# A change to a kernel

A Trainium2 kernel in Tile. Each change is traced through the code before it is run; then its result is given, and at the end why.

## The inputs

From the reference program:

~~~python
D_MODEL = 2048
BATCH = 1
SEQ = 256
DEPTH = 1
DEC_BATCH = 8
DEC_SEQ = 1
PAST_LEN = 2048
PAGE_SIZE = 128
HGRN_WIDTH = D_MODEL // 2
HGRN_HEAD_DIM = 128
HGRN_HEADS = HGRN_WIDTH // HGRN_HEAD_DIM
HGRN_CHUNK = 16
S5_WIDTH = D_MODEL - HGRN_WIDTH
S5_GROUP = 16
S5_GROUPS = S5_WIDTH // S5_GROUP
S5_STATE = 64
FFN_HIDDEN = -(-8 * D_MODEL // (3 * 256)) * 256
IN_PROJ_WIDTH = 4 * HGRN_WIDTH + S5_WIDTH + 2 * D_MODEL
RMS_EPS = 1e-6
kernel_name = 'hgrn2_s5_gated_hybrid_step'
_drawn_inputs = setup_inputs
def setup_inputs(seed: int = 0) -> dict:
    key = jax.random.key(seed)
    ks = jax.random.split(key, 26)
    nrm = jax.random.normal
    L, D, hw, sw = DEPTH, D_MODEL, HGRN_WIDTH, S5_WIDTH
    G, N, P = S5_GROUPS, S5_STATE, S5_GROUP
    inp = {}
    inp['x_prompt'] = nrm(ks[0], (BATCH, SEQ, D), jnp.float32)
    inp['x_sample'] = nrm(ks[1], (DEC_BATCH, DEC_SEQ, D), jnp.float32)
    inp['state_hgrn'] = 0.3 * nrm(ks[2], (L, DEC_BATCH, HGRN_HEADS, HGRN_HEAD_DIM, HGRN_HEAD_DIM), jnp.float32)
    inp['state_s5_re'] = 0.1 * nrm(ks[3], (L, DEC_BATCH, G, N), jnp.float32)
    inp['state_s5_im'] = 0.1 * nrm(ks[4], (L, DEC_BATCH, G, N), jnp.float32)
    inp['lb_logits'] = 0.1 * nrm(ks[5], (L + 1, hw), jnp.float32)
    inp['norm1_g'] = 1.0 + 0.02 * nrm(ks[6], (L, D), jnp.float32)
    inp['w_in'] = nrm(ks[7], (L, D, IN_PROJ_WIDTH), jnp.float32) * D ** -0.5
    inp['hgrn_norm_g'] = 1.0 + 0.02 * nrm(ks[8], (L, hw), jnp.float32)
    inp['s5_lam_re'] = -0.5 + 0.01 * nrm(ks[9], (L, G, N), jnp.float32)
    inp['s5_lam_im'] = (math.pi * jnp.arange(N, dtype=jnp.float32))[None, None, :] + 0.01 * nrm(ks[10], (L, G, N), jnp.float32)
    inp['s5_log_dt'] = jax.random.uniform(ks[11], (L, G), jnp.float32, math.log(1e-3), math.log(1e-1))
    inp['s5_B_re'] = nrm(ks[12], (L, G, N, P), jnp.float32) * (2 * P) ** -0.5
    inp['s5_B_im'] = nrm(ks[13], (L, G, N, P), jnp.float32) * (2 * P) ** -0.5
    inp['s5_C_re'] = nrm(ks[14], (L, G, P, N), jnp.float32) * N ** -0.5
    inp['s5_C_im'] = nrm(ks[15], (L, G, P, N), jnp.float32) * N ** -0.5
    inp['s5_D'] = nrm(ks[16], (L, sw), jnp.float32)
    inp['w_s5_glu'] = nrm(ks[17], (L, sw, 2 * sw), jnp.float32) * sw ** -0.5
    inp['w_proj_a'] = nrm(ks[18], (L, hw, D), jnp.float32) * hw ** -0.5
    inp['w_proj_b'] = nrm(ks[19], (L, sw, D), jnp.float32) * sw ** -0.5
    inp['w_out'] = nrm(ks[20], (L, D, D), jnp.float32) * D ** -0.5
    inp['norm2_g'] = 1.0 + 0.02 * nrm(ks[21], (L, D), jnp.float32)
    inp['w_ffn_up'] = nrm(ks[22], (L, D, 2 * FFN_HIDDEN), jnp.float32) * D ** -0.5
    inp['w_ffn_down'] = nrm(ks[23], (L, FFN_HIDDEN, D), jnp.float32) * FFN_HIDDEN ** -0.5
    inp['final_norm_g'] = 1.0 + 0.02 * nrm(ks[24], (D,), jnp.float32)
    return inp
def setup_inputs(seed=0):
    import zlib
    import numpy as np
    out = dict(_drawn_inputs(seed))
    spreads = {}
    factors = {'hgrn_norm_g': 8.0,
     's5_lam_re': 4.736,
     's5_C_re': 2.929,
     's5_C_im': 2.877,
     'norm2_g': 3.941,
     'final_norm_g': 2.819}
    for name, (base, spread) in spreads.items():
        noise = np.random.default_rng([zlib.crc32(name.encode()), seed]).standard_normal(out[name].shape)
        drawn = base * np.exp(spread * noise) if base else spread * noise
        out[name] = jnp.asarray(drawn.astype(out[name].dtype))
    for name, factor in factors.items():
        out[name] = (out[name] * factor).astype(out[name].dtype)
    return out
~~~

## The kernel

This version passes the check below. Parts that the changes do not touch are left out, as marked.

~~~python
import math
from contextlib import ExitStack
import concourse.bass as bass
import concourse.tile as tile
from concourse import mybir
from concourse._compat import with_exitstack
from concourse.masks import make_identity
F32 = mybir.dt.float32
F32R = mybir.dt.float32r
I32 = mybir.dt.int32
AF = mybir.ActivationFunctionType
ALU = mybir.AluOpType
MUL, ADD, SUB = ALU.mult, ALU.add, ALU.subtract
PSUM = bass.MemoryType.PSUM
DRAM = bass.MemoryType.DRAM
P = 128
D = 2048
NP = 256
NS = 8
NT = NP + NS
KD = D // P
HW = 1024
FF = 5632
NFF = FF // P
EPS = 1e-6
UK = 4
UN = 256
DEBUG = True
NRAW = 4
NSPL = 3
LATE = 130.0
SLACK = 0.0
AHEAD = 2500.0
AHEAD_S5 = 2500.0
PA = 7
TURN = "u0 u1 h0 u2 u3 h1 b0 h2 b1 h3 b2 b3 b4 b5 b6 b7".split()
def bc(ap, axis, n):
    shape = list(ap.shape)
    shape.insert(axis, n)
    return ap.unsqueeze(axis).broadcast_to(shape)
@with_exitstack
def hybrid_step(ctx: ExitStack, tc: tile.TileContext, x_prompt, x_sample, state_hgrn, state_s5_re,
# ... lines 43 to 47 left out
    PE, V, S, G = nc.tensor, nc.vector, nc.scalar, nc.gpsimd
    ctx.enter_context(tc.manual_schedule())
    clk = {"pe": 0.0, "v": 0.0, "a": 0.0, "g": 0.0, "q": 0.0}
    st = {"dma": 0, "split": 0, "mm": 0, "slot": 0, "cur": None, "table": None}
    wrote, read, rings, who = {}, {}, {}, {}
    def name_of(ap):
        t = ap.tensor
        n = t.name
        if n not in who:
            who[n] = None
            tag, meta = getattr(t, "tag", None), getattr(t, "tag_meta", None)
            bufs = getattr(meta, "bufs", None)
            if tag and bufs:
                ring = rings.setdefault(str(tag), [])
                ring.append(n)
# ... lines 63 to 66 left out
    def run(e, ns, out, ins, late=0.0):
# ... lines 68 to 70 left out
        for n in names:
            if not (e == "pe" and who[n] == "pe"):
                t = max(t, wrote.get(n, 0.0) + LATE)
        if who[o] != e:
# ... lines 75 to 85 left out
    def size(ap):
        n = 1
        for d in ap.shape[1:]:
            n *= d
        return n
    def tt(out, a, b, op):
        V.tensor_tensor(out, a, b, op=op)
        return run("v", 70 + 1.04 * size(out), out, (a, b))
    def stt(out, a, s, b, op0, op1):
        V.scalar_tensor_tensor(out, a, s, b, op0=op0, op1=op1)
        return run("v", 70 + 1.04 * size(out), out, (a, s, b))
    def ts(out, a, s1, s2=None, op0=MUL, op1=None):
        if op1 is None:
            V.tensor_scalar(out, a, s1, s2, op0=op0)
        else:
            V.tensor_scalar(out, a, s1, s2, op0=op0, op1=op1)
        return run("v", 70 + 0.6 * size(out), out, (a, s1, s2))
    def vcopy(out, a):
        V.tensor_copy(out, a)
        return run("v", 70 + 0.8 * size(out), out, (a,))
    def scan(out, a, b):
        V.tensor_tensor_scan(out, a, b, 0.0, op0=MUL, op1=ADD)
        return run("v", 70 + 1.04 * size(out), out, (a, b))
    def where(out, m, a):
        V.copy_predicated(out, m, a)
        return run("v", 70 + 1.04 * size(out), out, (out, m, a))
    def act(out, a, f=AF.Copy, **kw):
        S.activation(out, a, f, **kw)
        ns = 94 + 0.84 * size(out)
        if f not in (AF.Copy, AF.Square) and f != st["table"]:
            st["table"] = f
            ns += 1283
        return run("a", ns, out, (a, kw.get("scale"), kw.get("bias")))
    def mm(out, lhsT, rhs, start, stop):
        PE.matmul(out, lhsT, rhs, start=start, stop=stop)
        m = lhsT.shape[-1]
        run("pe", max(24, 0.4 * size(rhs)) if m <= 32 else max(214, 1.7 * size(rhs)), out, (lhsT, rhs))
    def tp(out, a, idn):
        PE.transpose(out, a, idn)
        run("pe", 109, out, (a, idn))
    def gdma(out, a):
        G.dma_start(out, a)
        run("g", 1000, out, (a,), 2500)
    const = ctx.enter_context(tc.tile_pool(name="const", bufs=1))
    wraw_p = ctx.enter_context(tc.tile_pool(name="wraw", bufs=NRAW))
    whi_p = ctx.enter_context(tc.tile_pool(name="whi", bufs=NSPL))
    wlo_p = ctx.enter_context(tc.tile_pool(name="wlo", bufs=NSPL))
    xa = ctx.enter_context(tc.tile_pool(name="xa", bufs=1))
    dram = ctx.enter_context(tc.tile_pool(name="dram", bufs=1, space=DRAM))
    accp = ctx.enter_context(tc.tile_pool(name="acc", bufs=2, space=PSUM))
    psp = ctx.enter_context(tc.tile_pool(name="ps", bufs=1, space=PSUM))
    free = [0, 1, 2, 3]
    class Bank:
        def __init__(self):
            self.k = free.pop(0)
            self.t = psp.tile([P, 512], F32, tag=f"ps{self.k}", name=f"ps{self.k}")
        def done(self):
            free.append(self.k)
    def banks(n):
        return [Bank() for _ in range(n)]
    wl = []
    def wlist(w, k, cols):
        for c in cols:
            k0 = 0
            while k0 < k:
                n = min(UK, k - k0)
                wl.append(w[k0 * P:(k0 + n) * P, c:c + UN].rearrange("(c p) n -> p c n", p=P))
                k0 += n
# ... lines 154 to 172 left out
    def load_to(n):
        while st["dma"] < min(n, len(wl)):
            i = st["dma"]
            k = wl[i].shape[1]
            t = wraw_p.tile([P, UK, UN], F32, tag="raw", name="raw")
            nc.sync.dma_start(t[:, :k], wl[i])
            run("q", 350 * k, t, (), 2000)
            raws[i] = (t, k)
            st["dma"] += 1
    def split_to(n):
        while st["split"] < min(n, len(wl)):
            i = st["split"]
            t, k = raws.pop(i)
            hi = whi_p.tile([P, UK, UN], F32R, tag="hi", name="hi")
            lo = wlo_p.tile([P, UK, UN], F32R, tag="lo", name="lo")
            act(hi[:, :k], t[:, :k])
            tt(lo[:, :k], t[:, :k], hi[:, :k].bitcast(F32), SUB)
            his[i] = (hi, lo, k)
            st["split"] += 1
    tasks, evacs = [], []
    class Side:
        def __init__(self, gen, ahead=0.0):
            self.gen, self.ahead, self.at = gen, ahead, 0
            self.dep = self.done = 0.0
        def due(self):
            return self.at <= st["slot"] and self.dep <= clk["pe"] + SLACK
        def step(self):
            st["cur"], was = self, self.done
# ... lines 201 to 206 left out
            if n:
                self.dep = self.done
                if self.done == was:
                    self.at = st["slot"] + 1
            return True
    def Task(gen, ahead=AHEAD):
        tasks.append(Side(gen, ahead))
    def push_evac(r):
        if hasattr(r, "send"):
            evacs.append(Side(r))
    def evac_step(force=False):
        if not evacs or not (force or evacs[0].due()):
            return False
        if not evacs[0].step():
            evacs.pop(0)
        return True
    def flush():
        while evac_step(True):
            pass
    class X:
        def __init__(self, hi, lo, ready=0):
            self.hi, self.lo, self.ready, self.when = hi, lo, ready, {}
        def split(self, a, b, src, scale=None, eng=None):
            act(self.hi[:, a:b], src)
            yield 1
            self.upto(b, tt(self.lo[:, a:b], src, self.hi[:, a:b].bitcast(F32), SUB))
        def upto(self, b, when):
            for c in range(self.ready, b):
                self.when[c] = when
            self.ready = b
    def advance(hurry=False):
        st["slot"] += 1
        while evac_step():
            pass
        for t in list(tasks):
            while (hurry or t.due()) and (hurry or max(clk["v"], clk["a"]) <= clk["pe"] + t.ahead):
                if not t.step():
                    tasks.remove(t)
                    break
                if hurry:
                    break
    def run_until(cond):
        n = 0
        if DEBUG and not cond():
            import traceback
            print("hurry at", st["slot"], {k: round(v / 1e3) for k, v in clk.items()}, traceback.extract_stack()[-2].lineno)
        while not cond():
            advance(True)
            n += 1
            assert n < 5000, "the side tasks don't move"
    def finish_tasks():
        run_until(lambda: not tasks)
    def gemm(x, k, evac):
        acc = accp.tile([P, 2, 512], F32, tag="acc", name="acc")
        k0 = 0
        while k0 < k:
            i = st["mm"]
            load_to(i + NRAW + NSPL - 1)
            split_to(i + NSPL)
            advance_evacs()
            hi, lo, n = his.pop(i)
            while x.ready < k0 + n:
                if not evac_step(True):
                    run_until(lambda: evacs or x.ready >= k0 + n)
            t = max([wrote[name_of(w)] for w in (hi, lo)] + [x.when[k0 + n - 1]]) + LATE
            if k0 == 0:
                t = max(t, read.get(name_of(acc), 0.0))
            clk["pe"] = max(clk["pe"], t)
            for j in range(2):
                o = acc[:, j, :NT]
                for q in range(n):
                    s = slice(P * j, P * j + P)
                    PE.matmul(o, hi[:, q, s], x.hi[:, k0 + q], start=(k0 + q == 0), stop=False)
                    PE.matmul(o, hi[:, q, s], x.lo[:, k0 + q], start=False, stop=False)
                    PE.matmul(o, lo[:, q, s], x.hi[:, k0 + q], start=False, stop=(k0 + q == k - 1))
                clk["pe"] += 339 * n
                for w in (hi, lo):
                    read[name_of(w)] = clk["pe"]
                wrote[name_of(acc)] = clk["pe"]
                advance()
            k0 += n
            st["mm"] += 1
        st["ended"] = (evac, acc[:, :, :NT])
    def advance_evacs():
        if "ended" in st:
            evac, acc = st.pop("ended")
            push_evac(evac(acc))
    def drain():
        advance_evacs()
        flush()
    def flat(t):
        return t.rearrange("p a c -> p (a c)")
    ident = const.tile([P, P], F32, name="ident")
    make_identity(nc, ident)
    ones = const.tile([P, P], F32, name="ones")
    V.memset(ones, 1.0)
    epst = const.tile([P, 1], F32, name="epst")
    V.memset(epst, EPS)
    warm = const.tile([P, 1], F32, name="warm")
    act(warm, epst, AF.Sqrt)
    gvec = const.tile([P, 80], F32, name="gvec")
    lbt = const.tile([P, 8], F32, name="lbt")
    omlb = const.tile([P, 8], F32, name="omlb")
    sgb_d = dram.tile([8, P, 2, NT], F32, name="sgb_d")
    is_d = dram.tile([4, NS, 2 * P], F32, name="is_d")
    u_d = [dram.tile([2, 4, P, 72], F32, name=f"u_d{p}") for p in range(4)]
    h = X(xa.tile([P, KD, NT], F32R, tag="xh", name="h_hi"), xa.tile([P, KD, NT], F32R, tag="xl", name="h_lo"))
    def rsqrt_small(out, v, t):
        act(out, v, AF.Sqrt)
        V.reciprocal(out, out)
        tt(t, out, out, MUL)
        tt(t, t, v, MUL)
        ts(t, t, -0.5, 1.5, MUL, ADD)
        tt(out, out, t, MUL)
    blocks = [(0, P, x_prompt[0, 0:P]), (P, P, x_prompt[0, P:NP]), (NP, NS, x_sample[:, 0])]
    mix = ctx.enter_context(ExitStack())
    mixp = mix.enter_context(tc.tile_pool(name="mix", bufs=1))
    u_de = mixp.tile([P, 8, 4, 72], F32, name="u_de")
    oaf = mixp.tile([P, 8, NT], F32, name="oaf")
    startx = ctx.enter_context(ExitStack())
    sp = startx.enter_context(tc.tile_pool(name="start", bufs=1))
    xb = []
    for o, n, src in blocks:
        xb.append(sp.tile([n, D], F32, name=f"x{o}"))
    for b in (2, 0, 1):
        for q in range(2):
            nc.sync.dma_start(xb[b][:, q * 1024:(q + 1) * 1024], blocks[b][2][:, q * 1024:(q + 1) * 1024])
    gn = sp.tile([80, P], F32, name="gn")
    r0 = 0
    for a, n in ((norm1_g[0], 16), (norm2_g[0], 16), (final_norm_g, 16), (hgrn_norm_g[0], 8), (s5_D[0], 8)):
        nc.scalar.dma_start(gn[r0:r0 + n], a.rearrange("(c p) -> c p", p=P))
        r0 += n
    nc.scalar.dma_start(gn[64:80], lb_logits.rearrange("a (c p) -> (a c) p", p=P))
    load_to(NRAW)
    pg, = banks(1)
    tp(pg.t[:, :80], gn, ident[:80, :80])
    vcopy(gvec, pg.t[:, :80])
    pg.done()
    ss = sp.tile([P, 4], F32, name="ss")
    ss2 = sp.tile([P, 4], F32, name="ss2")
    V.memset(ss, 0.5)
    V.memset(ss2, 0.5)
    sq = sp.tile([P, 1024], F32, name="sq")
    sq2 = sp.tile([P, 1024], F32, name="sq2")
    for b in (2, 0, 1):
        n = blocks[b][1]
        act(sq[:n], xb[b][:, 0:1024], AF.Square, accum_out=ss[:n, b:b + 1])
        V.scalar_tensor_tensor(sq2[:n], xb[b][:, 1024:2048], 1.0, xb[b][:, 1024:2048], op0=MUL, op1=MUL,
                               accum_out=ss2[:n, b:b + 1])
    rs = sp.tile([P, 4], F32, name="rs")
    rt = sp.tile([P, 4], F32, name="rt")
    tt(ss, ss, ss2, ADD)
    ts(ss, ss, 1.0 / D, EPS, MUL, ADD)
    rsqrt_small(rs, ss, rt)
    dg = sp.tile([NS, NS], F32, name="dg")
    ts(dg, ident[:NS, :NS], rs[:NS, 2:3])
    for q in range(2):
        s = slice(1024 * q, 1024 * q + 1024)
        ts(xb[0][:, s], xb[0][:, s], rs[:, 0:1])
        if q:
            act(xb[1][:, s], xb[1][:, s], scale=rs[:, 1:2])
        else:
            ts(xb[1][:, s], xb[1][:, s], rs[:, 1:2])
    split_to(2)
    def h_evac():
        for c in range(KD):
            px, = banks(1)
            cc = slice(c * P, c * P + P)
            for b in range(2):
                tp(px.t[:, b * P:b * P + P], xb[b][:, cc], ident)
            mm(px.t[:, NP:NT], xb[2][:, cc], dg, True, True)
            act(h.hi[:, c], px.t[:, :NT], scale=gvec[:, c:c + 1])
            stt(h.lo[:, c], px.t[:, :NT], gvec[:, c:c + 1], h.hi[:, c].bitcast(F32), MUL, SUB)
            px.done()
            h.upto(c + 1, clk["v"])
            yield 0
    push_evac(h_evac())
    def lb_evac():
        lt = const.tile([P, 4, 8], F32, name="lt")
        tt(lt[:, 0], gvec[:, 64:72], gvec[:, 72:80], ALU.max)
        tt(lt[:, 1], gvec[:, 64:72], lt[:, 0], SUB)
        tt(lt[:, 2], gvec[:, 72:80], lt[:, 0], SUB)
        act(lt[:, 1:3], lt[:, 1:3], AF.Exp)
        yield 2
        tt(lt[:, 3], lt[:, 1], lt[:, 2], ADD)
        V.reciprocal(lt[:, 3], lt[:, 3])
        tt(lbt, lt[:, 1], lt[:, 3], MUL)
        ts(omlb, lbt, -1.0, 1.0, MUL, ADD)
    push_evac(lb_evac())
    g2, gf = gvec[:, 16:32], gvec[:, 32:48]
    hng, s5d = gvec[:, 48:56], gvec[:, 56:64]
    s5x = ctx.enter_context(ExitStack())
    s5p = s5x.enter_context(tc.tile_pool(name="s5", bufs=1, side="right"))
    s5t = s5x.enter_context(tc.tile_pool(name="s5t", bufs=2, side="right"))
    V.memset(u_de[:, :, 0:3, 64:72], 0.0)
    u_st, u_done = {}, set()
    def small(shape, name):
        return s5p.tile(shape, F32, name=name)
    ext = [small([P, 4, 4, 2, 16], f"ext{k}") for k in range(2)]
    CA = [small([P, 4, 4, 2, 16], f"CA{k}") for k in range(2)]
    Kb = small([P, 3, P], "Kb")
    mk = small([P, 4, 64], "mk")
    E = [small([P, 4, 64], f"E{k}") for k in range(2)]
    H = [small([P, 4, 73], f"H{k}") for k in range(2)]
# ... lines 411 to 419 left out
    def u_evac(p):
        def f(acc):
            for j in range(2):
                n = 2 * p + j
                act(u_de[:, n, :, 0:64], acc[:, j, 0:NP].rearrange("p (c s) -> p s c", s=4))
                act(u_de[:, n, 3, 64:72], acc[:, j, NP:NT])
            gdma(u_d[p].rearrange("n s q c -> q n s c"), u_de[:, 2 * p:2 * p + 2])
            u_done.add(p)
            if p < 2:
                stack_u(p)
        return f
    def stack_u(p):
        v = s5t.tile([P, 2, 4, 72], F32, tag="ust", name="ust")
        for s in range(4):
            for n in range(2):
                gdma(v[32 * s:32 * s + 32, n], u_d[p][n, s].rearrange("(b q) c -> q b c", b=4))
        u_st[2 * p], u_st[2 * p + 1] = v[:, 0], v[:, 1]
    def own_exp(out, x, tmp):
# ... lines 438 to 442 left out
        ts(n, t, magic, None, SUB)
        stt(r, n, -0.693359375, x, MUL, ADD)
        stt(r, n, 2.12194440e-4, r, MUL, ADD)
        ts(p, r, 1.9875691500e-4)
        yield 0
        for c in (1.3981999507e-3, 8.3334519073e-3, 4.1665795894e-2, 1.6666665459e-1, 5.0000001201e-1, 1.0):
            stt(p, p, c, r, ADD, MUL)
        yield 0
        ti = t.bitcast(I32)
        ts(ti, ti, 23, None, ALU.logical_shift_left)
        stt(out, p, 1.0, t, ADD, MUL)
    def sincos(s, c, th, tmp, itmp):
        t, n, r, r2 = (tmp[:, k] for k in range(4))
        ts(t, th, 2.0 / math.pi, 12582912.0, MUL, ADD)
        ts(n, t, 12582912.0, None, SUB)
        stt(r, n, -1.5703125, th, MUL, ADD)
        stt(r, n, -4.837512969970703125e-4, r, MUL, ADD)
        stt(r, n, -7.54978995489188216e-8, r, MUL, ADD)
        tt(r2, r, r, MUL)
        yield 0
        ts(s, r2, -1.9515295891e-4)
        for k in (8.3321608736e-3, -1.6666654611e-1):
            stt(s, s, k, r2, ADD, MUL)
        stt(s, s, 1.0, r, ADD, MUL)
        yield 0
        ts(c, r2, 2.443315711809948e-5)
        for k in (-1.388731625493765e-3, 4.166664568298827e-2, -0.5):
            stt(c, c, k, r2, ADD, MUL)
        ts(c, c, 1.0, None, ADD)
        yield 0
# ... lines 473 to 485 left out
    def cmul(o_re, o_im, a_re, a_im, b_re, b_im, t1, t2):
        tt(t1, a_re, b_re, MUL)
        tt(t2, a_im, b_im, MUL)
        tt(o_re, t1, t2, SUB)
        tt(t1, a_re, b_im, MUL)
        tt(t2, a_im, b_re, MUL)
        tt(o_im, t1, t2, ADD)
    pn = small([96, P], "pn")
    ld2 = small([96, 2], "ld2")
    nc.scalar.dma_start(pn[0:32], s5_lam_re[0].rearrange("(t g) n -> t (g n)", g=2))
    nc.scalar.dma_start(pn[32:64], s5_lam_im[0].rearrange("(t g) n -> t (g n)", g=2))
    nc.scalar.dma_start(ld2[64:96], s5_log_dt[0].rearrange("(t g) -> t g", g=2))
    h0n = small([P, 2, 2, P], "h0n")
    for r, a in enumerate((state_s5_re, state_s5_im)):
        nc.scalar.dma_start(h0n[:, r], a[0].rearrange("b (t g) n -> (b t) (g n)", g=2).rearrange("(a p) x -> p a x", p=P))
    BC = {}
    def load_bc(nt):
        Bs = s5t.tile([P, 2, 4, 16], F32, tag="Bs", name="Bs")
        Cn = s5t.tile([P, 2, 64], F32, tag="Cn", name="Cn")
        for r, (b, c) in enumerate(((s5_B_re, s5_C_re), (s5_B_im, s5_C_im))):
            rows = b[0].rearrange("g n c -> (g n) c")[512 * nt:512 * nt + 512]
            gdma(Bs[:, r], rows.rearrange("(t p) c -> p t c", p=P))
            gdma(Cn[:, r], c[0].rearrange("g c n -> (g c) n")[P * nt:P * nt + P])
        BC[nt] = (Bs, Cn)
    load_bc(0)
    def s5_task():
        while len(free) < 2:
            yield 1
        pt, ph = banks(2)
        vcopy(pn[64:96].rearrange("t (g n) -> t g n", g=2), bc(ld2[64:96], 2, 64))
        V.tensor_reduce(gmask[:, 0:1], rowg, axis=mybir.AxisListType.X, op=ADD)
        tp(pt.t[:, :96], pn, ident[:96, :96])
        for r in range(2):
            for a in range(2):
                tp(ph.t[:, r * 256 + a * 128:r * 256 + a * 128 + 128], h0n[:, r, a], ident)
        yield 2
        par = small([P, 3, 32], "par")
        vcopy(flat(par), pt.t[:, :96])
        lr, li, ld = (par[:, k] for k in range(3))
        h0 = small([P, 2, 8, 32], "h0")
        act(h0.rearrange("p r b t -> p (r b t)"), ph.t)
        pt.done()
        ph.done()
        tmp = small([P, 4, 32], "tmp")
        itmp = s5p.tile([P, 3, 32], I32, name="itmp")
        dt, mag, th, cs, sn = (small([P, 32], k) for k in ("dt", "mag", "th", "cs", "sn"))
        yield from own_exp(dt, ld, tmp)
        yield 0
        tt(th, li, dt, MUL)
        tt(dt, lr, dt, MUL)
        yield from own_exp(mag, dt, tmp)
# ... lines 537 to 543 left out
        A = [a[:, :, 1] for a in Ap]
# ... lines 545 to 571 left out
        Z = [small([P, 32, 4], f"Z{k}") for k in range(2)]
        q1, q2 = (s5t.tile([P, 256], F32, tag=f"t{k}", name=f"t{k}") for k in range(2))
# ... lines 574 to 577 left out
        W = [small([P, 2, 32], f"W{k}") for k in range(2)]
        cmul(nr, rd, cs, sn, cs, sn, t1, t2)
        cmul(W[0][:, 0], W[1][:, 0], nr, rd, nr, rd, t1, t2)
        u1, u2 = (s5t.tile([P, 256], F32, tag=f"t{k}", name=f"t{k}") for k in (2, 3))
        for lv in range(2):
# ... lines 583 to 585 left out
            for k in range(3):
# ... lines 587 to 590 left out
                yield 0
                if k == 2 and lv:
                    break
                o = (W[0][:, 1], W[1][:, 1]) if k == 2 else (q1[:, 32 * k:32 * k + 32], q2[:, 32 * k:32 * k + 32])
                cmul(*o, wr, wi, wr, wi, t1, t2)
                wr, wi = o
# ... lines 597 to 601 left out
        gi = s5p.tile([P, 2], I32, name="gi")
# ... lines 603 to 613 left out
        def four(k):
            return s5t.tile([P, 256], F32, tag=f"t{k}", name=f"t{k}")
        for nt in range(8):
            T = slice(4 * nt, 4 * nt + 4)
# ... lines 618 to 622 left out
            if nt + 1 < 8:
                load_bc(nt + 1)
            for g in range(2):
                act(cx[:, :, g], Cn, scale=gmask[:, g:g + 1])
            p1, p2, p3, p4 = (four(k).rearrange("p (t j c) -> p t j c", t=4, j=4) for k in range(4))
            zr4, zi4 = (bc(z[:, T], 3, 16) for z in Z)
# ... lines 629 to 638 left out
            for g in range(2):
                s = slice(64 * g, 64 * g + 64)
                act(ext[0][s, :, :, g], p1[s])
                act(ext[1][s, :, :, g], p3[s])
# ... lines 643 to 646 left out
            for r in range(2):
                tp(pc.t[:, r * P:r * P + P], cx[:, r].rearrange("p g n -> p (g n)"), ident)
            yield 2
            pcv = pc.t[:, 0:256].rearrange("p (r t x) -> p r t x", r=2, t=4)
            for g in range(2):
                s = slice(64 * g, 64 * g + 64)
                act(Cc[s], pcv[s, :, :, 16 * g:16 * g + 16])
            act(nCi, Cc[:, 1], scale=-1.0)
            pc.done()
            while len(free) < 2:
                yield 1
            pw = banks(2)
            for r in range(2):
                for b in range(4):
                    tp(pw[r].t[:, b * P:b * P + P], ext[r][:, b].rearrange("p j g c -> p (j g c)"), ident)
            yield 1
            p1, p2, p3, p4 = (four(k).rearrange("p (t j c) -> p t j c", t=4, j=4) for k in range(4))
# ... lines 664 to 677 left out
            for g in range(2):
                s = slice(64 * g, 64 * g + 64)
                act(CA[0][s, :, :, g], p1[s])
                act(CA[1][s, :, :, g], p3[s])
# ... lines 682 to 693 left out
            for b in range(4):
                s = slice(32 * b, 32 * b + 32)
                for r in range(2):
                    mm(pk.t[s, 0:96], ext[r][:, b, 3].rearrange("p g c -> p (g c)"),
                       CA[r][:, b, 0:3].rearrange("p j g c -> p (j g c)"), r == 0, r == 1)
            a1, a2 = (four(q).rearrange("p (t k j) -> p t k j", t=4, k=8) for q in range(2, 4))
# ... lines 700 to 703 left out
            for b in range(4):
                s = slice(32 * b, 32 * b + 32)
                act(Kb[s, :, s], pk.t[s, 0:96].rearrange("p (j c) -> p j c", j=3))
            pk.done()
# ... lines 708 to 711 left out
            for r in range(2):
                t = pvb[r].t
                for b in range(4):
                    mm(t[:, b * 72:b * 72 + 72], W1[r][:, b], u_st[nt][:, b], True, True)
                pv.append(t[:, 0:288].rearrange("p (b c) -> p b c", b=4))
            yield 2
# ... lines 718 to 735 left out
            yield 0
            c1, c2 = (four(q).rearrange("p (t j) -> p t j", j=64) for q in (0, 2))
            tt(c1, E[0], xr, MUL)
            tt(c2, E[1], xi, MUL)
            tt(H[0][:, :, 1:65], c1, c2, SUB)
            yield 0
            c1, c2 = (four(q).rearrange("p (t j) -> p t j", j=64) for q in (0, 2))
            tt(c1, E[0], xi, MUL)
            tt(c2, E[1], xr, MUL)
            tt(H[1][:, :, 1:65], c1, c2, ADD)
            yield 2
            for r in range(2):
# ... lines 748 to 753 left out
            ud = u_de[:, nt]
            mm(yt[:, 0:216], Kb[:, 0], flat(ud[:, 0:3]), True, False)
            mm(yt[:, 72:216], Kb[:, 1], flat(ud[:, 0:2]), False, False)
            mm(yt[:, 144:216], Kb[:, 2], ud[:, 0], False, False)
            for s in range(4):
                for r in range(2):
                    for b in range(4):
                        j = s + 1 if s < 3 else 0
                        rhs = H[r][:, b, 0:72] if s < 3 else H[r][:, b, 1:73]
                        mm(yt[32 * b:32 * b + 32, 72 * s:72 * s + 72], CA[r][:, b, j].rearrange("p g c -> p (g c)"),
                           rhs, False, s == 3 and r == 1)
                if s % 2:
                    yield 1
            yield 1
            stt(flat(ud), flat(ud), s5d[:, nt:nt + 1], yt[:, 0:288], MUL, ADD)
            yb.done()
        u_done.add("y")
# ... lines 771 to 774 left out
        for r in range(2):
            tp(po.t[0:32, r * P:r * P + P], hp[:, r], ident)
        for r in range(2):
            for a in range(2):
                tp(po2.t[:, (2 * r + a) * P:(2 * r + a + 1) * P],
                   hs[:, r, 4 * a:4 * a + 4].rearrange("p b t -> p (b t)"), ident)
        yield 2
        fo = small([32, 2, P], "fo")
# ... lines 783 to 786 left out
        po2.done()
        for r, (a, b) in enumerate(((re_prompt, re_sample), (im_prompt, im_sample))):
            gdma(a[0, 0].rearrange("(t g) n -> t (g n)", g=2), fo[:, r])
            gdma(b[0].rearrange("b (t g) n -> (b t) (g n)", g=2).rearrange("(a p) x -> p a x", p=P), fo2[:, r])
# ... lines 791 to 795 left out
    hp1 = hgx.enter_context(tc.tile_pool(name="hg1", bufs=1))
    hp2 = hgx.enter_context(tc.tile_pool(name="hg2", bufs=2))
    smask = hp1.tile([P, 512], F32, name="smask")
    V.memset(smask, 1.0)
    V.memset(smask.rearrange("p (c t) -> p c t", t=16)[:, :, 0], 0.0)
    cmask = hp1.tile([P, 2, P], F32, name="cmask")
# ... lines 802 to 808 left out
    q2 = hp1.tile([P, 4, 8, 16], F32, name="q2")
    k2 = hp1.tile([P, 4, 8, 16], F32, name="k2")
    qz = hp1.tile([P, NS, 32], F32, name="qz")
    V.memset(qz, 0.0)
    sel = hp1.tile([P, NS], F32, name="sel")
    tt(sel, ident[:, 0:NS], ident[:, 32:32 + NS], ADD)
    tt(sel, sel, ident[:, 64:64 + NS], ADD)
    tt(sel, sel, ident[:, 96:96 + NS], ADD)
    V.memset(q2[:, :, 0:4], 0.0)
    V.memset(k2[:, :, 4:8], 0.0)
    fa = hp1.tile([P, 4, 32], F32, name="fa")
    fr = hp1.tile([P, 4, 32], F32, name="fr")
    V.memset(fa, 0.0)
    V.memset(fr, 0.0)
    for lv, (k, r, a0, a1) in enumerate(((2, 1, 0, 0), (4, 2, 3, 4), (8, 4, 5, 8), (8, 0, 1, 8))):
        V.memset(fr[:, lv].rearrange("p (c k) -> p c k", k=k)[:, :, r], 1.0)
        if a1 > a0:
            V.memset(fa[:, lv].rearrange("p (c k) -> p c k", k=k)[:, :, a0:a1], 1.0)
    hd = [dict() for _ in range(4)]
    def og_evac(p):
        def f(acc):
            if p > 1:
                run_until(lambda: hd[p - 2].get("back", 0) == 2)
            def steps():
                sg = hp1.tile([P, 2, NT], F32, tag="sg", name="sg")
                og = hp2.tile([P, 2, NT], F32, tag="ogs", name="ogs")
                act(sg, acc, AF.Sigmoid)
                yield 1
                tt(og, acc, sg, MUL)
                hd[p]["og"] = og
            return steps()
        return f
    def f_evac(p):
        def g(acc):
            if p:
                run_until(lambda: "fk" in hd[p - 1])
            def steps():
                sg = hp1.tile([P, 2, NT], F32, tag="sg", name="sg")
                f = hp1.tile([P, 2, NT], F32, tag="f", name="f")
                act(sg, acc, AF.Sigmoid)
                yield 1
                for j in range(2):
                    n = 2 * p + j
                    ts(f[:, j], sg[:, j], omlb[:, n:n + 1], lbt[:, n:n + 1], MUL, ADD)
                hd[p]["f"] = f
            return steps()
        return g
    def q_evac(p):
        def g(acc):
            d = hd[p]
            run_until(lambda: "e" in d)
            e1, e2 = d["e"]
            qp = acc[:, :, 0:NP]
            tt(e1, qp, e1, MUL)
            tt(e2, qp, e2, MUL)
            vcopy(d["sm"][:, 2], acc[:, :, NP:NT])
            d["q"] = True
        return g
    def i_evac(p):
        def g(acc):
            if p:
                run_until(lambda: "ix" in hd[p - 1])
            t = hp1.tile([P, 2, NT], F32, tag="i", name="i")
            act(t, acc)
            hd[p]["i"] = t
        return g
    def front_task(p):
        d = hd[p]
        while "f" not in d or (p and "s1" not in hd[p - 1]):
            yield 1
        yield 1
        f = d["f"]
        sm = hp2.tile([P, 3, 2, NS], F32, tag="sm", name="sm")
        d["sm"] = sm
        k = hp1.tile([P, 2, NP], F32, tag="k", name="k")
        act(k, f[:, :, 0:NP], AF.Copy, scale=-1.0, bias=1.0)
        g = hp1.tile([P, 2, NP], F32, tag="g", name="g")
        act(g, f[:, :, 0:NP], AF.Ln)
        vcopy(sm[:, 0], f[:, :, NP:NT])
        ts(sm[:, 1], f[:, :, NP:NT], -1.0, 1.0, MUL, ADD)
        d["fk"] = True
        yield 1
        b = hp1.tile([P, 2, NP], F32, tag="b", name="b")
        scan(flat(b), smask, flat(g))
        e1, e2 = (hp1.tile([P, 2, NP], F32, tag=f"e{q}", name=f"e{q}") for q in range(1, 3))
# ... lines 894 to 900 left out
        act(e2, g, AF.Exp)
        act(e3, g, AF.Exp, scale=-1.0)
        tt(bch, bch[:, :, 15:16].broadcast_to([P, 32, 16]), bch, SUB)
        yield 1
        act(e4, b, AF.Exp)
        d["e"] = (e1, e2)
        dec = hp1.tile([P, 34], F32, tag="dec", name="dec")
        decr = hp1.tile([P, 34], F32, tag="decr", name="decr")
# ... lines 909 to 912 left out
        fq = hp1.tile([P, 4, 32], F32, tag="fq", name="fq")
        fk = hp1.tile([P, 4, 32], F32, tag="fk", name="fk")
        fw = hp1.tile([P, 4, 32], F32, tag="fw", name="fw")
# ... lines 916 to 919 left out
        dtot = hp1.tile([P, 2], F32, tag="dtot", name="dtot")
# ... lines 921 to 925 left out
        kd, ku = e3, e4
        while "q" not in d or (p and hd[p - 1].get("back", 0) < 2):
            yield 1
        qin, qd = e1, e2
        q1 = hp1.tile([P, 8, 2, 16], F32, tag="q1", name="q1")
        k1 = hp1.tile([P, 8, 2, 16], F32, tag="k1", name="k1")
        q3 = hp1.tile([P, 2, 8, 16], F32, tag="q3", name="q3")
        k3 = hp1.tile([P, 32, 16], F32, tag="k3", name="k3")
        lvl = lambda f, lv, n: f[:, lv].rearrange("p (a k) -> p a k", k=n)
        rev = lambda lv, n: fk[:, lv, ::-1].rearrange("p (a k) -> p a k", k=n)
        by = lambda t, n: ch(t).rearrange("p (a k) t -> p a k t", k=n)
# ... lines 937 to 949 left out
        sc = hp1.tile([P, 4, P], F32, tag="sc", name="sc")
# ... lines 951 to 953 left out
        for j in range(2):
            plv, pdg = pas[j].t[:, 0:2 * P], pas[j].t[:, 2 * P:4 * P]
            for m in range(2):
                c0 = t0 = m * P
                b = 2 * j + m
                tp(pkn.t[:, b * P:b * P + P], k3[:, b], ident)
                mm(pdg[:, c0:c0 + P], kd[:, j, t0:t0 + P], qd[:, j, t0:t0 + P], True, True)
                mm(plv[:, c0:c0 + P], k2f[:, b], q2f[:, b], True, False)
                for a in range(2):
                    mm(plv[64 * a:64 * a + 32, c0 + 64 * a + 32:c0 + 64 * a + 64], k1[:, 2 * b + a], q1[:, 2 * b + a],
                       False, False)
                for a in range(4):
                    s = t0 + 32 * a
                    mm(plv[32 * a:32 * a + 16, c0 + 32 * a + 16:c0 + 32 * a + 32], ku[:, j, s:s + 16],
                       qin[:, j, s + 16:s + 32], False, True)
                yield 1
        yield 1
# ... lines 971 to 977 left out
        knat = hp1.tile([P, 4, P], F32, tag="knat", name="knat")
# ... lines 979 to 987 left out
        for j in range(2):
            tp(pis.t[0:NS, j * P:j * P + P], it[:, j, NP:NT], ident)
        for j in range(2):
            for m in range(2):
                c0 = (2 * j + m) * P
                tp(pin.t[:, c0:c0 + P], it[:, j, m * P:m * P + P], ident)
        d["ix"] = True
        yield 2
        isn = hp1.tile([NS, 2 * P], F32, tag="isn", name="isn")
        act(isn, pis.t[0:NS, 0:2 * P])
        gdma(is_d[p], isn)
        d["is"] = True
        inat = hp1.tile([P, 4, P], F32, tag="inat", name="inat")
        act(flat(inat), pin.t)
# ... lines 1002 to 1008 left out
        for q in range(4):
            mm(pds.t[:, q * P:q * P + P], knat[:, q], inat[:, q], True, True)
        yield 2
        s1 = hp1.tile([P, 2, P], F32, tag="s1", name="s1")
        s2 = hp1.tile([P, 2, P], F32, tag="s2", name="s2")
# ... lines 1014 to 1016 left out
        for j in range(2):
            stt(s2[:, j], s1[:, j], dtot[:, j:j + 1], pdv[:, j, 1], MUL, ADD)
        pds.done()
        gdma(hg_prompt[0, 0, 2 * p:2 * p + 2].rearrange("h k v -> k h v"), s2)
        d["s1"] = s1
    def sample_task(p):
        d = hd[p]
        while p and hd[p - 1].get("back", 0) < 2:
            yield 1
        s0 = []
        for j in range(2):
            t = hp2.tile([P, NS, P], F32, tag="s0", name="s0")
# ... lines 1029 to 1033 left out
        def ibcast(j):
            t = hp1.tile([P, NS, P], F32, tag="ib", name="ib")
            gdma(t, is_d[p, :, j * P:j * P + P].partition_broadcast(P))
            return t
        ib = ibcast(0)
        for j in range(2):
            for m in range(NS):
                act(s0[j][:, m], s0[j][:, m], scale=sm[:, 0, j, m:m + 1])
                if m % 2:
                    yield 0
# ... lines 1044 to 1053 left out
    def back_task(p, j):
# ... lines 1055 to 1064 left out
        inat, sc, s1 = d["inat"], d["sc"], d["s1"]
        rows = pm.t[:, 2 * P + NS:3 * P + NS]
        for i in range(2):
            for b in range(4):
                m = 4 * i + b
                mm(rows[32 * b:32 * b + 32], qz[:, m], d[f"smp{j}"][:, m], i == 0, i == 1)
        o = po.t[:, 0:NT]
        mm(o[:, 0:P], inat[:, 2 * j], sc[:, 2 * j], True, True)
        mm(o[:, P:NP], inat[:, 2 * j + 1], sc[:, 2 * j + 1], True, False)
        mm(o[:, P:NP], s1[:, j], d["q3"][:, j], False, True)
        ro = hp1.tile([P, P], F32, tag="ro", name="ro")
        act(ro, rows)
        yield 1
        mm(o[:, NP:NT], ro, sel, True, True)
        yield 2
        o2 = hp2.tile([P, NT], F32, tag="o2", name="o2")
        act(o2, o, AF.Square)
        yield 2
        mm(pm.t[:, 0:NT], ones, o2, True, True)
        yield 2
        act(o2, pm.t[:, 0:NT], AF.Ln, scale=1.0 / P, bias=epst)
        act(o2, o2, AF.Exp, scale=-0.5)
        yield 1
        t = oaf[:, n]
        stt(t, o, hng[:, n:n + 1], o2, MUL, MUL)
        po.done()
        pm.done()
        tt(t, t, d["og"][:, j], MUL)
        d["back"] = d.get("back", 0) + 1
    def gb_evac(p):
        def f(acc):
            sg = hp1.tile([P, 2, NT], F32, tag="sg", name="sg")
            act(sg, acc, AF.Sigmoid)
            gdma(sgb_d[p], sg)
        return f
# ... lines 1100 to 1112 left out
    mg = mgx.enter_context(tc.tile_pool(name="mg", bufs=1))
    mg2 = mgx.enter_context(tc.tile_pool(name="mg2", bufs=2))
    part = mg.tile([P, KD, NT], F32, name="part")
    oa = X(mg.tile([P, 8, NT], F32R, name="oa_hi"), mg.tile([P, 8, NT], F32R, name="oa_lo"))
    def oa_evac():
        for n in range(0, 8, 2):
            yield from oa.split(n, n + 2, oaf[:, n:n + 2])
    push_evac(oa_evac())
    def sig_evac(sg):
        return lambda acc: act(sg, acc, AF.Sigmoid)
    def pa_evac(p, sg):
        return lambda acc: tt(part[:, 2 * p:2 * p + 2], acc, sg, MUL)
    def pa_pair(p):
        sg = mg2.tile([P, 2, NT], F32, tag="sga", name="sga")
        gemm(h, KD, sig_evac(sg))
        gemm(oa, 8, pa_evac(p, sg))
    z = X(mg.tile([P, 8, NT], F32R, name="z_hi"), mg.tile([P, 8, NT], F32R, name="z_lo"))
    def z_task():
        while "y" not in u_done:
            yield 1
        for n in range(8):
            zt = mg2.tile([P, NT], F32, tag="zt", name="zt")
            act(zt[:, 0:NP].rearrange("p (c s) -> p s c", s=4), u_de[:, n, :, 0:64], AF.Gelu)
            act(zt[:, NP:NT], u_de[:, n, 3, 64:72], AF.Gelu)
            yield 0
            act(z.hi[:, n], zt)
            z.upto(n + 1, tt(z.lo[:, n], zt, z.hi[:, n].bitcast(F32), SUB))
            yield 0
# ... lines 1141 to 1145 left out
    xtp = ctx.enter_context(tc.tile_pool(name="x2", bufs=1, side="right"))
    x2 = xtp.tile([P, KD, NT], F32, name="x2")
    obx = ctx.enter_context(ExitStack())
    obp = obx.enter_context(tc.tile_pool(name="ob", bufs=1, side="right"))
    xrp = obx.enter_context(tc.tile_pool(name="xr", bufs=2, side="right"))
    ob = X(obp.tile([P, 8, NT], F32R, name="ob_hi"), obp.tile([P, 8, NT], F32R, name="ob_lo"))
    def x_task():
        def load(q):
            xr = xrp.tile([P, 3, UN], F32, tag="xr", name="xr")
            for b, (o, n, src) in enumerate(blocks):
                gdma(xr[:n, b], src[:, q * UN:(q + 1) * UN])
            return xr
        ahead = [load(0)]
        for q in range(8):
# ... lines 1160 to 1163 left out
            for j in range(2):
                c = 2 * q + j
                while not free:
                    yield 1
                px, = banks(1)
                for b, (o, n, _) in enumerate(blocks):
                    tp(px.t[:, o:o + n], xr[:n, b, j * P:j * P + P], ident[:n, :n])
                yield 1
                act(x2[:, c], px.t[:, :NT])
                px.done()
    Task(x_task())
    def glu_evac(p, sg):
        def f(acc):
            t = mg2.tile([P, 2, NT], F32, tag="zo", name="zo")
            tt(t, acc, sg, MUL)
            yield 1
            yield from ob.split(2 * p, 2 * p + 2, t)
        return f
    for p in range(4):
        sg = mg2.tile([P, 2, NT], F32, tag="sga", name="sga")
# ... lines 1184 to 1187 left out
    mgd = X(xa.tile([P, KD, NT], F32R, tag="xh", name="m_hi"), xa.tile([P, KD, NT], F32R, tag="xl", name="m_lo"))
    def pb_evac(p, sg):
        def f(acc):
            tt(sg, acc, sg, MUL)
            yield 1
            tt(sg, sg, part[:, 2 * p:2 * p + 2], ADD)
            yield 1
            yield from mgd.split(2 * p, 2 * p + 2, sg)
        return f
    for p in range(8):
        sg = mg2.tile([P, 2, NT], F32, tag="sga", name="sga")
# ... lines 1199 to 1205 left out
    fp = ctx.enter_context(tc.tile_pool(name="ffn", bufs=1))
    fp2 = ctx.enter_context(tc.tile_pool(name="ffn2", bufs=2))
    x2g = X(fp.tile([P, KD, NT], F32R, name="x2g_hi"), fp.tile([P, KD, NT], F32R, name="x2g_lo"))
    ff = (fp.tile([P, 22, NT], F32R, name="ff_hi"), fp.tile([P, 22, NT], F32R, name="ff_lo"))
    sqa = fp.tile([P, NT], F32, name="sqa")
    V.memset(sqa, 0.0)
    def sumsq(p):
        sq = fp2.tile([P, 2, NT], F32, tag="sq", name="sq")
        act(sq, x2[:, 2 * p:2 * p + 2], AF.Square)
        yield 1
        for j in range(2):
            tt(sqa, sqa, sq[:, j], ADD)
    def out_evac(p):
        def f(acc):
            q = slice(2 * p, 2 * p + 2)
            tt(x2[:, q], acc, x2[:, q], ADD)
            yield 1
            for n in (2 * p, 2 * p + 1):
                act(x2g.hi[:, n], x2[:, n], scale=g2[:, n:n + 1])
            yield 1
            for n in (2 * p, 2 * p + 1):
                stt(x2g.lo[:, n], x2[:, n], g2[:, n:n + 1], x2g.hi[:, n].bitcast(F32), MUL, SUB)
            x2g.upto(2 * p + 2, clk["v"])
            yield from sumsq(p)
# ... lines 1230 to 1232 left out
    rst = fp.tile([P, NT], F32, name="rst")
    rv = fp.tile([P, NT], F32, name="rv")
    rt2 = fp.tile([P, NT], F32, name="rt2")
    def norm2_evac():
        yield 2
        pm, = banks(1)
        mm(pm.t[:, 0:NT], ones, sqa, True, True)
        yield 2
        ts(rv, pm.t[:, 0:NT], 1.0 / D, EPS, MUL, ADD)
        pm.done()
        V.memset(sqa, 0.0)
        rsqrt_small(rst, rv, rt2)
    advance_evacs()
    push_evac(norm2_evac())
    def g_evac(sl):
        def f(acc):
            t = fp2.tile([P, 2, NT], F32, tag="ft", name="ft")
            tt(t, acc, bc(rst, 1, 2), MUL)
            yield 1
            act(sl, t, AF.Silu)
        return f
    def up_evac(x, p, sl):
        def f(acc):
            t = fp2.tile([P, 2, NT], F32, tag="ft", name="ft")
            tt(t, acc, bc(rst, 1, 2), MUL)
            tt(t, t, sl, MUL)
            yield 1
            yield from x.split(2 * p, 2 * p + 2, t)
        return f
    def down_evac(p):
        return lambda acc: tt(x2[:, 2 * p:2 * p + 2], acc, x2[:, 2 * p:2 * p + 2], ADD)
    ynp = flat(xa.tile([P, KD, NT], F32, tag="xh", name="ynp"))[:, 0:2 * D].rearrange("p (m x) -> p m x", m=2)
    yns = flat(xa.tile([P, KD, NT], F32, tag="xl", name="yns"))[0:NS, 0:D]
    fin = {}
    def last_evac(p):
        def f(acc):
# ... lines 1269 to 1277 left out
            xg = fp2.tile([P, 2, NT], F32, tag="sl", name="xg")
# ... lines 1279 to 1293 left out
    for hf in range(2):
        fx = X(*ff)
        for p in range(11):
            sl = fp2.tile([P, 2, NT], F32, tag="sl", name="sl")
# ... lines 1298 to 1305 left out
    fr_ = fp.tile([P, 3, 4], F32, name="fr_")
# ... lines 1307 to 1319 left out
_INS = ['x_prompt', 'x_sample', 'state_hgrn', 'state_s5_re', 'state_s5_im', 'lb_logits', 'norm1_g', 'w_in',
        'hgrn_norm_g', 's5_lam_re', 's5_lam_im', 's5_log_dt', 's5_B_re', 's5_B_im', 's5_C_re', 's5_C_im', 's5_D',
        'w_s5_glu', 'w_proj_a', 'w_proj_b', 'w_out', 'norm2_g', 'w_ffn_up', 'w_ffn_down', 'final_norm_g']
_OUTS = [((1, 256, 2048), 'float32'), ((8, 1, 2048), 'float32'), ((1, 1, 8, 128, 128), 'float32'),
         ((1, 1, 64, 64), 'float32'), ((1, 1, 64, 64), 'float32'), ((1, 8, 8, 128, 128), 'float32'),
         ((1, 8, 64, 64), 'float32'), ((1, 8, 64, 64), 'float32')]
def kernel(**inputs):
# ... lines 1327 to 1333 left out
    for name in _INS:
        a = _np.ascontiguousarray(inputs[name])
        arrays[f"in_{name}_dram"] = a
        args.append(nc.dram_tensor(f"in_{name}_dram", a.shape, _mybir.dt.from_np(a.dtype), kind="ExternalInput").ap())
    for i, (shape, dtype) in enumerate(_OUTS):
        dt = _mybir.dt.from_np(_np.dtype(dtype))
        args.append(nc.dram_tensor(f"out_{i}_dram", shape, dt, kind="ExternalOutput").ap())
# ... lines 1341 to 1345 left out
~~~

## The check

Each version is built for the chip and then run in the instruction-level simulator with its race detector on. The run must end, and the outputs must be finite and agree with the reference within bounds. A version can fail by a data race, a semaphore race, a deadlock, NaN or inf, wrong values, a read of memory that it has not written, or a refusal by the build. The simulator fills memory that was never written with NaN and refuses most reads of bytes that still belong to an earlier tile. Tile gives a tile its slot at its first write; tiles of one tag take their slots in the order in which the code first writes them, while other ready work may be reordered; a deadlock over slots is found when the kernel is built.

## Change 1, to the kernel above

~~~diff
--- before.py
+++ after.py
@@ -262,7 +262,7 @@
         while k0 < k:
             i = st["mm"]
             load_to(i + NRAW + NSPL - 1)
-            split_to(i + NSPL)
+            split_to(i + (NSPL if i else 1))
             advance_evacs()
             hi, lo, n = his.pop(i)
             while x.ready < k0 + n:
@@ -328,7 +328,8 @@
     xb = []
     for o, n, src in blocks:
         xb.append(sp.tile([n, D], F32, name=f"x{o}"))
-    for b in (2, 0, 1):
+    nc.scalar.dma_start(xb[2], blocks[2][2])
+    for b in range(2):
         for q in range(2):
             nc.sync.dma_start(xb[b][:, q * 1024:(q + 1) * 1024], blocks[b][2][:, q * 1024:(q + 1) * 1024])
     gn = sp.tile([80, P], F32, name="gn")
@@ -337,48 +338,58 @@
         nc.scalar.dma_start(gn[r0:r0 + n], a.rearrange("(c p) -> c p", p=P))
         r0 += n
     nc.scalar.dma_start(gn[64:80], lb_logits.rearrange("a (c p) -> (a c) p", p=P))
-    load_to(NRAW)
+    load_to(4)
+    ss = sp.tile([P, 2, 3], F32, name="ss")
+    V.memset(ss, 0.5)
+    sq = sp.tile([P, 1024], F32, name="sq")
+    sq2 = sp.tile([P, 1024], F32, name="sq2")
+    def ssq_a(b, c0, c1, out):
+        n = blocks[b][1]
+        act(sq[:n, 0:c1 - c0], xb[b][:, c0:c1], AF.Square, accum_out=out[:n])
+    def ssq_v(b, c0, c1, out):
+        n = blocks[b][1]
+        V.scalar_tensor_tensor(sq2[:n, 0:c1 - c0], xb[b][:, c0:c1], 1.0, xb[b][:, c0:c1], op0=MUL, op1=MUL,
+                               accum_out=out[:n])
+    ssl = sp.tile([P, 1], F32, name="ssl")
+    rs = sp.tile([P, 3], F32, name="rs")
+    rt = sp.tile([P, 3], F32, name="rt")
+    def rows(b, a, c0, c1):
+        ts(xb[b][:, c0:c1], xb[b][:, c0:c1], rs[:blocks[b][1], a:a + 1])
+    ssq_a(2, 0, 1024, ss[:, 0, 1:2])
+    ssq_v(2, 1024, 2048, ss[:, 1, 1:2])
+    ssq_a(0, 0, 1024, ss[:, 0, 0:1])
+    ssq_v(0, 1024, 2048, ss[:, 1, 0:1])
+    tt(ss[:, 0, 0:2], ss[:, 0, 0:2], ss[:, 1, 0:2], ADD)
+    ts(ss[:, 0, 0:2], ss[:, 0, 0:2], 1.0 / D, EPS, MUL, ADD)
+    rsqrt_small(rs[:, 0:2], ss[:, 0, 0:2], rt[:, 0:2])
+    ssq_a(1, 0, 1024, ss[:, 0, 2:3])
+    rows(0, 0, 0, 512)
+    rows(2, 1, 0, 512)
+    ssq_v(1, 1024, 1536, ss[:, 1, 2:3])
+    ssq_a(1, 1536, 2048, ssl)
+    stt(ss[:, 0, 2:3], ss[:, 0, 2:3], ssl, ss[:, 1, 2:3], ADD, ADD)
+    ts(ss[:, 0, 2:3], ss[:, 0, 2:3], 1.0 / D, EPS, MUL, ADD)
+    rsqrt_small(rs[:, 2:3], ss[:, 0, 2:3], rt[:, 2:3])
+    rows(1, 2, 0, 512)
     pg, = banks(1)
     tp(pg.t[:, :80], gn, ident[:80, :80])
     vcopy(gvec, pg.t[:, :80])
     pg.done()
-    ss = sp.tile([P, 4], F32, name="ss")
-    ss2 = sp.tile([P, 4], F32, name="ss2")
-    V.memset(ss, 0.5)
-    V.memset(ss2, 0.5)
-    sq = sp.tile([P, 1024], F32, name="sq")
-    sq2 = sp.tile([P, 1024], F32, name="sq2")
-    for b in (2, 0, 1):
-        n = blocks[b][1]
-        act(sq[:n], xb[b][:, 0:1024], AF.Square, accum_out=ss[:n, b:b + 1])
-        V.scalar_tensor_tensor(sq2[:n], xb[b][:, 1024:2048], 1.0, xb[b][:, 1024:2048], op0=MUL, op1=MUL,
-                               accum_out=ss2[:n, b:b + 1])
-    rs = sp.tile([P, 4], F32, name="rs")
-    rt = sp.tile([P, 4], F32, name="rt")
-    tt(ss, ss, ss2, ADD)
-    ts(ss, ss, 1.0 / D, EPS, MUL, ADD)
-    rsqrt_small(rs, ss, rt)
-    dg = sp.tile([NS, NS], F32, name="dg")
-    ts(dg, ident[:NS, :NS], rs[:NS, 2:3])
-    for q in range(2):
-        s = slice(1024 * q, 1024 * q + 1024)
-        ts(xb[0][:, s], xb[0][:, s], rs[:, 0:1])
-        if q:
-            act(xb[1][:, s], xb[1][:, s], scale=rs[:, 1:2])
-        else:
-            ts(xb[1][:, s], xb[1][:, s], rs[:, 1:2])
-    split_to(2)
     def h_evac():
         for c in range(KD):
             px, = banks(1)
             cc = slice(c * P, c * P + P)
-            for b in range(2):
-                tp(px.t[:, b * P:b * P + P], xb[b][:, cc], ident)
-            mm(px.t[:, NP:NT], xb[2][:, cc], dg, True, True)
+            for b, (o, n, _) in enumerate(blocks):
+                tp(px.t[:, o:o + n], xb[b][:, cc], ident[:n, :n])
             act(h.hi[:, c], px.t[:, :NT], scale=gvec[:, c:c + 1])
             stt(h.lo[:, c], px.t[:, :NT], gvec[:, c:c + 1], h.hi[:, c].bitcast(F32), MUL, SUB)
             px.done()
             h.upto(c + 1, clk["v"])
+            if c % 4 == 1 and c < 12:
+                for b, a in ((0, 0), (2, 1), (1, 2)):
+                    rows(b, a, 128 * c + 384, 128 * c + 896)
+            if c in (2, 6):
+                split_to(c // 4 + 2)
             yield 0
     push_evac(h_evac())
     def lb_evac():
@@ -507,8 +518,8 @@
             gdma(Bs[:, r], rows.rearrange("(t p) c -> p t c", p=P))
             gdma(Cn[:, r], c[0].rearrange("g c n -> (g c) n")[P * nt:P * nt + P])
         BC[nt] = (Bs, Cn)
-    load_bc(0)
     def s5_task():
+        load_bc(0)
         while len(free) < 2:
             yield 1
         pt, ph = banks(2)
~~~

### Trace

1. The diff, hunk by hunk.
 - `gemm`: for i = 0, `split_to(3)` becomes `split_to(1)`. Tags `raw` (4 slots), `hi` and `lo` (3 each).
 - `xb[2]`, [8, 2048], now comes through one `nc.scalar.dma_start`; `xb[0]` and `xb[1]` stay on sync in two halves each.
 - Statistics: `ss` becomes [P, 2, 3], `ssl` [P, 1] is new, `rs` and `rt` are [P, 3]; `ss2` and `dg` go. Rows are scaled in column pieces by `rows`, and `split_to(2)` before `h_evac` goes.
 - `h_evac`: `xb[2]` is transposed with `ident[:8, :8]` instead of multiplied by `dg`; `rows` runs at some c, and `split_to` at c = 2 and 6.
 - `load_bc(0)` moves into `s5_task`.

2. Weight ring, first gemm. `load_to(4)` writes raw 0..3. At i = 0 `load_to(6)` writes raw 4 and raw 5, which need the slots of raw 0 and raw 1. In the old code `split_to(2)` had already emitted the readers of both. Now raw 0 is read by the following `split_to(1)`, and raw 1 by `split_to(2)` at c = 2. Can this form a cycle? The waiting instructions are DMAs on sync. The releasing reads are `act(hi...)` on scalar and `tt(lo...)` on vector. They need raw 0 and raw 1, already issued ahead of raw 4 on sync, and fresh `hi`/`lo` slots. Nothing they need sits behind raw 4 in the sync queue among the printed lines. The wait graph is raw 4 -> split 0 -> raw 0, acyclic. Ready work on other engines may pass a blocked first write, so the slot order of the tag alone does not deadlock it. A scheduler that walked all engines strictly in code order would stop here; no printed line establishes that `manual_schedule` does so.

3. Split counts. At i = 0 `his.pop(0)` finds entry 0 after `split_to(1)`. The readiness loop then forces c = 0..3; c = 2 gives split = 2. At i = 1 `load_to(7)` writes raw 6, needing the slot of raw 2, which may be unsplit if c = 6 has not been reached. `split_to(4)` follows and reads raw 2 and raw 3. The same acyclic shape results: the readers are on scalar and vector. Split 3 takes `hi` slot 0, whose matmul readers of i = 0 are already emitted. At i = 2 `load_to(8)` writes raw 7, needing raw 3, split at i = 1. From there the old cadence holds.

4. If `advance()` inside gemm 0 runs `h_evac` to c = 6, `split_to(3)` makes split 2 in the third `hi` slot. At most three splits are alive before the matmuls of i = 0 are emitted in full. If c = 6 comes after i = 1, the call does nothing because split is already 4. Both c = 2 and c = 6 find entries in `raws`, since 0..3 are loaded.

5. Statistics columns. Column 0 is block 0, column 1 is block 2, column 2 is block 1. `ssq_a(2, 0, 1024, ss[:, 0, 1:2])` writes 8 partitions of `ss[:, 0, 1]`; `ssq_v` writes 8 partitions of `ss[:, 1, 1]`. Partitions 8..127 hold 0.5 from the memset, so the sum is 1.0 and the square root is finite. Block 0 covers 0:1024 and 1024:2048.

6. Block 1: scalar covers 0:1024 into `ss[:, 0, 2]`, vector 1024:1536 into `ss[:, 1, 2]`, scalar 1536:2048 into `ssl`. The last writes all 128 partitions, so `ssl` has no unwritten byte. The `stt` adds all three; 2048 columns are each counted once. The scale 1/D and EPS follow once per column. `ssl` is a [P, 1] float32 pointer scalar beside [P, 1] inputs, all from partition 0. Does the vector read of `ssl` need a wait on scalar? Tile tracks the access, so the removed blocks take no manual wait with them.

7. Do squares read already scaled data? `rows(0, 0, 0, 512)` and `rows(2, 1, 0, 512)` come after all squares of blocks 0 and 2. `rows(1, 2, 0, 512)` comes after all three pieces of block 1. Tile keeps the write-after-read edges, so the sums see raw input.

8. Scaling against the transposes. Initially columns 0:512 serve c = 0..3. At c = 1 the range is 128 + 384 = 512 to 1024, for c = 4..7. At c = 5 it is 1024:1536, for c = 8..11. At c = 9 it is 1536:2048, for c = 12..15. c = 13 is excluded by `c < 12`. Every column is scaled exactly once, before its transpose. The calls in `h_evac` use pairs (0, 0), (2, 1), (1, 2), the same mapping as step 5; no block takes another's factor.

9. The transpose of block 2: input [8, 128], identity [8, 8], output `px.t[:, 256:264]`, [128, 8]. The scaled rows replace `dg`. The three outputs cover 0:264, so `px.t[:, :NT]` is all written. All of it is TensorE writing one bank in queue order, with no open accumulation group. The Trainium skill says a first_mm clears bits, not data, so earlier columns survive.

10. `xb[2]` on the scalar queue: a DMA waits for its completion semaphore before readers, which Tile sets. `gn` DMAs follow on the same queue into another tile. `gvec` is copied after the statistics but before `h_evac` uses it. The removed `dg`, `ss2` have no printed reader left.

11. `rows` is captured by `h_evac`; printed reuses of that name, in `load_bc` and `back_task`, are local to other functions and do not rebind it. Bank use in `h_evac` is still one bank taken and returned within a step.

12. `load_bc(0)` now runs on the first step of `s5_task`, before any yield, so `BC[0]` exists and its DMAs are emitted before nt = 0 reads it. Tags `Bs` and `Cn` have two slots; nt + 1 = 1 takes the second. These loads read inputs only and wait on nothing behind them.

13. Left-out lines: `step`, `run` and `name_of` decide the model clock, and their handling of a ring predecessor with no recorded read is not visible. They emit no instruction in what is printed.

14. Weighing. Values, coverage and column mapping close at steps 5 to 9. The riskiest new access is the write of raw 4 and raw 5 emitted before the splits that free their slots; it closes because `nc.sync.dma_start(t[:, :k], wl[i])` waits on sync while `act(hi[:, :k], t[:, :k])` and the `tt` run on other engines with all inputs issued. The forecast is a pass, with a build-time slot deadlock as the main remaining risk.

Verdict before the run: it passes the check (chance of passing: 70 in 100).

### Result

The version passed the check.

## Why change 1 passed

A near version deadlocked:

~~~text
DeadlockException: Deadlock detected!
Tile hi_312 (needed by I-314, InstActivation from kernel.py::113) is waiting for a slot of tag 'hi' (without tag= or offset=, a tile's tag is its name) of pool 'whi' (bufs=3); all of that tag's slots are held by hi_213, hi_238, hi_281.
Tile raw_431 (needed by I-432, InstDMACopy from kernel.py::178) is waiting for a slot of tag 'raw' (without tag= or offset=, a tile's tag is its name) of pool 'wraw' (bufs=4); all of that tag's slots are held by raw_131, raw_209, raw_211, raw_367.
[cut]
~~~

From that version to this one:

~~~diff
--- before.py
+++ after.py
@@ -389,5 +389,5 @@
                 for b, a in ((0, 0), (2, 1), (1, 2)):
                     rows(b, a, 128 * c + 384, 128 * c + 896)
-            if c % 4 == 2:
+            if c in (2, 6):
                 split_to(c // 4 + 2)
             yield 0
~~~

The place most easily broken is the `hi` ring of three slots, because `h_evac` now emits splits from inside the first `gemm`. Its `yield 0` most likely leaves it due (`step` is partly left out). The `advance()` after the j = 0 matmuls can then run all remaining chunks before the j = 1 matmuls, which still read `hi` entry 0.

`if c in (2, 6)` calls `split_to(2)` and `split_to(3)`. With `split_to(1)` in `gemm`, exactly three entries are alive. The fourth comes from `split_to(4)` at i = 1, after every matmul of i = 0 has been emitted.

The near version used `c % 4 == 2`, so c = 10 called `split_to(4)`. The message fits: `hi_312` is the fourth split, and `hi_213`, `hi_238`, `hi_281` hold the slots. Likely, the scalar queue stops at I-314. Later `h_evac` transposes need PSUM banks that scalar must drain, and the j = 1 matmuls that would free `hi_213` stand behind them. `raw_431` is a consequence: likely it is entry 7, waiting for entry 3 (`raw_131`), which the blocked split reads.

The deciding rule is slot release after the last reader, shown by the code's order and the message.

On a chip. No chip run of this version is shown, and a pass in the simulator leaves that open.

The trace in hindsight. The forecast was right. Step 4 decided it: through c = 6 there are three splits, which fit three `hi` slots before the matmuls of i = 0 are all emitted. It did not say that chunks 7 to 15 add none, nor name the PSUM-bank link that makes a fourth fatal. Step 14 ranked the `raw` writes as the main risk; the near run shows `hi` as the root and a later `raw` entry as blocked behind it. Step 13 rested on left-out lines, and step 2 left open how the schedule treats a blocked first write. The pass settles that raw 4 and raw 5, written before the splits that free their slots, build without a cycle, and that step 3's cadence holds.

To carry over. When ring-tile writes move into a generator that can run between two reads of an older tile of that ring, count the writes it can emit before the last of those reads, add the tiles of that ring still alive, the older one included, and compare with `bufs`.
